# A change to a kernel

A Trainium2 kernel in Tile. Each change is traced through the code before it is run; then its result is given, and at the end why.

## The inputs

From the reference program:

~~~python
D_MODEL = 1024
BATCH = 1
SEQ = 2048
DEPTH = 1
MIX_WIDTH = 2 * D_MODEL
GDN_WIDTH = MIX_WIDTH // 2
MLSTM_WIDTH = MIX_WIDTH - GDN_WIDTH
GDN_HEADS = 8
GDN_DK = GDN_WIDTH // GDN_HEADS
GDN_DV = GDN_WIDTH // GDN_HEADS
MLSTM_HEADS = 8
MLSTM_DV = MLSTM_WIDTH // MLSTM_HEADS
MLSTM_DQK = MLSTM_DV // 2
CONV_K = 5
CHUNK = 64
RMS_EPS = 1e-6
L2_EPS = 1e-6
GDN_IN_SIZES = (GDN_WIDTH, GDN_WIDTH, GDN_WIDTH, GDN_WIDTH, 2 * GDN_HEADS, 2 * GDN_HEADS)
MLSTM_IN_SIZES = (MLSTM_HEADS * MLSTM_DQK, MLSTM_HEADS * MLSTM_DQK, MLSTM_WIDTH, MLSTM_WIDTH, MLSTM_WIDTH, 4 * MLSTM_HEADS)
GDN_IN = sum(GDN_IN_SIZES)
MLSTM_IN = sum(MLSTM_IN_SIZES)
IN_WIDTH = GDN_IN + MLSTM_IN
kernel_name = 'hybrid_gdn_mlstm_bidir_block'
_drawn_inputs = setup_inputs
def setup_inputs(seed: int = 0) -> dict:
    key = jax.random.key(seed)
    ks = jax.random.split(key, 16)
    f32 = jnp.float32
    x = jax.random.normal(ks[0], (BATCH, SEQ, D_MODEL), f32)
    norm_pre_w = 1.0 + 0.02 * jax.random.normal(ks[1], (DEPTH, D_MODEL), f32)
    w_in = jax.random.normal(ks[2], (DEPTH, D_MODEL, IN_WIDTH), f32) * (D_MODEL ** -0.5)
    gdn_conv_w = jax.random.normal(ks[3], (DEPTH, CONV_K, 3 * GDN_WIDTH), f32) * (CONV_K ** -0.5)
    gdn_a_log = jnp.log(jax.random.uniform(ks[4], (DEPTH, 2, GDN_HEADS), f32, 1.0, 16.0))
    dt = jnp.exp(jax.random.uniform(ks[5], (DEPTH, 2, GDN_HEADS), f32, float(np.log(1e-3)), float(np.log(1e-1))))
    gdn_dt_bias = dt + jnp.log(-jnp.expm1(-dt))
    gdn_norm_w = 1.0 + 0.02 * jax.random.normal(ks[6], (DEPTH, GDN_DV), f32)
    mlstm_conv_w = jax.random.normal(ks[7], (DEPTH, CONV_K, 2 * MLSTM_HEADS * MLSTM_DQK), f32) * (CONV_K ** -0.5)
    i_bias = 0.1 * jax.random.normal(ks[8], (DEPTH, 2, MLSTM_HEADS), f32)
    f_bias = jnp.linspace(3.0, 6.0, MLSTM_HEADS, dtype=f32) + 0.1 * jax.random.normal(ks[9], (DEPTH, 2, MLSTM_HEADS), f32)
    mlstm_gate_bias = jnp.concatenate([i_bias, f_bias], axis=1)
    mlstm_norm_w = 1.0 + 0.02 * jax.random.normal(ks[10], (DEPTH, MLSTM_WIDTH), f32)
    w_out = jax.random.normal(ks[11], (DEPTH, MIX_WIDTH, D_MODEL), f32) * (MIX_WIDTH ** -0.5)
    norm_post_w = 1.0 + 0.02 * jax.random.normal(ks[12], (DEPTH, D_MODEL), f32)
    return {'x': x, 'norm_pre_w': norm_pre_w, 'w_in': w_in, 'gdn_conv_w': gdn_conv_w,
            'gdn_a_log': gdn_a_log, 'gdn_dt_bias': gdn_dt_bias, 'gdn_norm_w': gdn_norm_w,
            'mlstm_conv_w': mlstm_conv_w, 'mlstm_gate_bias': mlstm_gate_bias, 'mlstm_norm_w': mlstm_norm_w,
            'w_out': w_out, 'norm_post_w': norm_post_w}
def setup_inputs(seed=0):
    import zlib
    import numpy as np
    out = dict(_drawn_inputs(seed))
    spreads = {}
    factors = {}
    for name, (base, spread) in spreads.items():
        noise = np.random.default_rng([zlib.crc32(name.encode()), seed]).standard_normal(out[name].shape)
        drawn = base * np.exp(spread * noise) if base else spread * noise
        out[name] = jnp.asarray(drawn.astype(out[name].dtype))
    for name, factor in factors.items():
        out[name] = (out[name] * factor).astype(out[name].dtype)
    return out
~~~

## The kernel

This version passes the check below. Parts that the changes do not touch are left out, as marked.

~~~python
from contextlib import ExitStack
import concourse.bass as bass
import concourse.tile as tile
from concourse import mybir
from concourse.masks import make_identity
from concourse._compat import with_exitstack
F32 = mybir.dt.float32
F32R = mybir.dt.float32r
AF = mybir.ActivationFunctionType
ALU = mybir.AluOpType
PSUM = bass.MemoryType.PSUM
DRAM = bass.MemoryType.DRAM
P = 128
TB = 512
# ... lines 15 to 37 left out
):
    nc = tc.nc
    S, D = x.shape[1], x.shape[2]
    H = D // P
    KC = D // P
    NC = S // P
    NB = S // TB
    CB = TB // P
    U = 2 * H
    GW = H * P
    M0 = 4 * GW + 4 * H
    QW = H * 64
    x2, out2, win, wout = x[0], out[0], w_in[0], w_out[0]
    const = ctx.enter_context(tc.tile_pool(name="const", bufs=1, reuse_waits="tile"))
# ... lines 52 to 65 stand in the diff
    acc_d = dram.tile([P, NC, D], F32, name="acc_d")
    ident = const.tile([P, P], F32, name="ident")
    make_identity(nc, ident)
    half = const.tile([P, CB], F32, name="half")
    nc.gpsimd.memset(half, 0.5)
    mhalf = const.tile([P, CB], F32, name="mhalf")
    nc.gpsimd.memset(mhalf, -0.5)
    npre = const.tile([P, KC], F32, name="npre")
# ... lines 74 to 79 left out
    def cvec(name, src, n):
        t = const.tile([P, n], F32, name=name)
        nc.sync.dma_start(out=t, in_=src.partition_broadcast(P))
# ... lines 83 to 99 left out
    def run(gen):
        for _ in gen:
            pass
    def lead(fill):
        for _ in range(6 * KC):
# ... lines 105 to 108 left out
    def weave(side, fill, n_side, n_fill, extra=iter(()), every=1):
        i = at = 0
        for share in side:
            i += 1
            share = share or 1
            at += share
            for _ in range(n_fill * at // n_side - n_fill * (at - share) // n_side):
                next(fill, None)
            if i % every == 0:
                next(extra, None)
        run(extra)
    def finish_block(pool, ps, tag, o, so, b, zslot, eps_col, gain):
# ... lines 121 to 132 left out
        nc.gpsimd.tensor_tensor(
            out=o, in0=o, in1=rs.unsqueeze(2).broadcast_to([P, CB, P]), op=ALU.mult
        )
        def rest():
            pt = ps.tile([P, TB], F32, tag=tag, name="pt")
# ... lines 138 to 150 left out
    with ExitStack() as p1:
        hpool = p1.enter_context(tc.tile_pool(name="hpool", bufs=1, reuse_waits="tile"))
        wpool = p1.enter_context(tc.tile_pool(name="wpool", bufs=4, reuse_waits="tile"))
        ps_a = p1.enter_context(tc.tile_pool(name="ps_a", bufs=3, space=PSUM, reuse_waits="tile"))
        ps_t = p1.enter_context(tc.tile_pool(name="ps_t", bufs=2, space=PSUM, reuse_waits="tile"))
        hh, hl = [], []
        for b in range(NB):
            hh.append(hpool.tile([P, KC, TB], F32R, name=f"hh{b}"))
            hl.append(hpool.tile([P, KC, TB], F32R, name=f"hl{b}"))
# ... lines 160 to 191 stand in the diff
            order += [[(i * GW + h * P, P)] for i in (1, 0, 2)]
        order += [[(3 * GW + h * P, P)] for h in range(NZ, H)]
        for i in range(H // 2):
            order += [[(M0 + QW + i * P, P)], [(M0 + 2 * QW + 2 * i * P, P)]]
            order += [[(M0 + i * P, P)], [(M0 + 2 * QW + (2 * i + 1) * P, P)]]
# ... lines 197 to 206 stand in the diff
        later = []
        def flush():
            now = later[:]
            later.clear()
# ... lines 211 to 216 stand in the diff
                for i, (l, r) in enumerate(((wh, hh), (wh, hl), (wl, hh))):
                    nc.tensor.matmul(
                        ps, l[:, k % KH, :], r[b][:, k, :],
                        start=(k == 0 and i == 0), stop=(k == KC - 1 and i == 2),
                    )
                    yield
            flush()
            return ps
        gdn = p1.enter_context(ExitStack())
        c1 = gdn.enter_context(tc.tile_pool(name="c1", bufs=1, reuse_waits="tile"))
        nG = c1.tile([P, U, NC], F32, name="nG")
        sc = c1.tile([P, U, NC], F32, name="sc")
# ... lines 229 to 232 left out
        def gdn_z(h, pool, bufs):
            w = take_w(3 * GW + h * P)
            for b in range(NB):
                ps = yield from project(w, b)
                zt = pool.tile([P, TB], F32, tag="tk", name="zt", bufs=bufs)
                nc.scalar.activation(out=zt, in_=ps, func=AF.Silu)
                nc.sync.dma_start(out=zg_d[h][:, b * TB : (b + 1) * TB], in_=zt)
        def gates(go, gs, psg):
# ... lines 241 to 257 left out
            ga = gs.enter_context(tc.tile_pool(name="ga", bufs=1, reuse_waits="tile"))
# ... lines 259 to 273 left out
            Y = ga.tile([P, 3 * U, NC], F32, name="Y")
# ... lines 275 to 365 left out
            for q in range(NB):
                for d, rhs in ((0, ident), (1, anti)):
# ... lines 368 to 386 left out
                    wait.append((mr, q, d))
                    if len(wait) > 1:
                        columns(*wait.pop(0))
            yield KC
            columns(*wait.pop(0))
# ... lines 392 to 422 left out
        with ExitStack() as st_:
            zpool = st_.enter_context(tc.tile_pool(name="zpool", bufs=1, reuse_waits="tile"))
            rstack = st_.enter_context(ExitStack())
            rp = rstack.enter_context(tc.tile_pool(name="rp", bufs=1, side="right", reuse_waits="tile"))
            grow = rp.tile([2 * NG, S], F32, name="grow")
            fill = chain([gdn_z(h, zpool, 3) for h in range(NZ)])
            with ExitStack() as xs_:
                xp = xs_.enter_context(tc.tile_pool(name="xp", bufs=2, reuse_waits="tile"))
                ps_x = xs_.enter_context(tc.tile_pool(name="ps_x", bufs=3, space=PSUM, reuse_waits="tile"))
                for src, n, dst in ((gdn_conv_w, n_gct, gcw), (mlstm_conv_w, n_mct, mcw)):
                    raw = xp.tile([5 * n, P], F32, tag="cwr", name="cwr")
                    nc.sync.dma_start(out=raw, in_=src[0].rearrange("k (t p) -> (k t) p", p=P))
                    pt = ps_t.tile([P, TB], F32, tag="tr", name="pt")
                    nc.tensor.transpose(pt[:, : 5 * n], raw, ident[: 5 * n, : 5 * n])
                    nc.vector.tensor_copy(out=dst, in_=pt[:, : 5 * n])
                for b in range(NB):
                    xs = []
                    for i in range(CB):
# ... lines 441 to 448 left out
                        )
                        rs = xp.tile([P, 1], F32, tag=f"rs{i}", name="rs")
                        nc.gpsimd.tensor_tensor(out=rs, in0=ss, in1=mhalf[:, 0:1], op=ALU.pow)
                        nc.vector.tensor_scalar(
                            out=xt, in0=xt, scalar1=rs, scalar2=None, op0=ALU.mult
# ... lines 454 to 459 stand in the diff
                        for i in range(CB):
                            nc.tensor.transpose(
                                pt[:, i * P : (i + 1) * P], xs[i][:, k * P : (k + 1) * P], ident
                            )
                        nc.scalar.activation(
                            out=hh[b][:, k, :], in_=pt, func=AF.Copy, scale=npre[:, k : k + 1]
                        )
                        nc.vector.scalar_tensor_tensor(
                            out=hl[b][:, k, :], in0=pt, scalar=npre[:, k : k + 1],
                            in1=hh[b][:, k, :].bitcast(F32), op0=ALU.mult, op1=ALU.subtract,
                        )
                    ps = ps_a.tile([P, TB], F32, tag="acc", name="acc")
                    for k, part in [(0, 0), (0, 1)] + [(k, i) for k in range(1, KC) for i in (1, 0)]:
                        n, h_ = (2 * NG, hh) if part == 0 else (NG, hl)
                        nc.tensor.matmul(
                            ps[:n], wg[k // KH][0][:, k % KH, :n], h_[b][:, k, :],
                            start=(k + part == 0), stop=(k == KC - 1 and part == 0),
                        )
                    nc.scalar.copy(out=grow[:, b * TB : (b + 1) * TB], in_=ps[: 2 * NG, :])
                    for _ in range(3 * KC + (b == NB - 1)):
                        next(fill, None)
# ... lines 481 to 488 left out
        def conv_tile(pool, c0, cw, n_ct, ct, place, consume):
# ... lines 490 to 504 left out
            for b in range(NB):
                ps = yield from project(w, b)
                raw = pool.tile([P, TB + 4], F32, tag="raw", name="raw", bufs=3)
# ... lines 508 to 528 left out
        def bcol(t, u, cs, w=P):
            return t[:, u, cs].unsqueeze(2).broadcast_to([P, cs.stop - cs.start, w])
        PB = CB
        gps = gdn.enter_context(ExitStack())
        ps_k = gps.enter_context(tc.tile_pool(name="ps_k", bufs=3, space=PSUM, reuse_waits="tile"))
        with tc.tile_pool(name="cpool", bufs=2, reuse_waits="tile") as cpool:
            def new_acc(b):
                return cpool.tile([P, TB], F32, tag="acc", name="cacc")
            def gdn_k(h):
                def consume(so, b):
                    cs = slice(b * CB, (b + 1) * CB)
# ... lines 540 to 554 left out
                    tk = cpool.tile([P, CB, P], F32, tag="tk", name="tk", bufs=3)
# ... lines 556 to 558 left out
            def gdn_q(h):
                kqs = {}
                dg = cpool.tile([P, 32, 2 * NC], F32, tag="dg", name="dg", bufs=1)
                def place(b):
                    kq = cpool.tile([P, 2, TB], F32, tag="kq", name="kq")
# ... lines 564 to 569 left out
                def consume(so, b):
                    kq = kqs.pop(b)
                    cs = slice(b * CB, (b + 1) * CB)
                    nc.sync.dma_start(
                        out=kv_d[h][:, cs, 3, :], in_=so.rearrange("p (c i) -> p c i", i=P)
                    )
                    pt = transposed(so)
                    e = ssq[:, h, cs]
                    sumsq(cpool, pt, e)
# ... lines 579 to 582 left out
                    for d in range(2):
                        u = d * H + h
                        e = cpool.tile([P, CB, P], F32, tag=f"E{d}", name="E")
# ... lines 586 to 589 left out
                        nc.gpsimd.tensor_tensor(out=e, in0=e, in1=bcol(nG, u, cs), op=ALU.add)
                        nc.gpsimd.affine_select(
                            out=e, in_=e, compare_op=ALU.is_ge, fill=NEG, base=0,
                            pattern=[[0, CB], [1 if d == 0 else -1, P]],
                            channel_multiplier=-1 if d == 0 else 1,
                        )
# ... lines 596 to 602 stand in the diff
                        c = b * CB + i
                        ts_ = slice(i * P, (i + 1) * P)
                        pk = ps_k.tile([P, 2, P], F32, tag="kk", name="pk")
                        nc.tensor.matmul(pk, kq[:, 1, ts_], kq[:, :, ts_], start=True, stop=True)
# ... lines 607 to 624 stand in the diff
                yield from conv_tile(cpool, h * P, gcw, n_gct, h, place, consume)
            def gdn_v(h):
                def consume(so, b):
                    cs = slice(b * CB, (b + 1) * CB)
                    pt = transposed(so)
                    tk = cpool.tile([P, CB, P], F32, tag="tk", name="tk", bufs=3)
                    nc.vector.tensor_tensor(out=tk, in0=pt, in1=bcol(nk, h, cs), op=ALU.mult)
                    nc.sync.dma_start(out=kv_d[h][:, cs, 2, :], in_=tk)
                yield from conv_tile(cpool, 2 * GW + h * P, gcw, n_gct, 2 * H + h, new_acc, consume)
            def gdn_head(h):
                yield from gdn_k(h)
                yield from gdn_q(h)
                yield from gdn_v(h)
            for h in range(H):
                run(gdn_head(h))
            flush()
        gdn.close()
        def macc(b):
            return mpool.tile([P, TB], F32, tag="acc", name="cacc")
        def m_k(i):
            def consume(so, b):
                cs = slice(b * CB, (b + 1) * CB)
                pt = transposed(so)
                nc.sync.dma_start(
                    out=mkq_d[i].rearrange("j p c s i -> (j p) c s i")[:, cs, 0, :],
                    in_=so.rearrange("p (c i) -> p c i", i=P),
# ... lines 651 to 657 stand in the diff
                            in1=bcol(wkc, d * H + h, cs, 64), op=ALU.mult,
                        )
                    nc.sync.dma_start(
                        out=mwv_d[h][:, cs, 0:P], in_=tk.rearrange("p c d k -> p c (d k)")
                    )
            yield from conv_tile(mpool, M0 + QW + i * P, mcw, n_mct, H // 2 + i, macc, consume)
# ... lines 664 to 683 stand in the diff
                pt = transposed(vt)
                tk = mpool.tile([P, CB, P + 1], F32, tag="raw", name="tv", bufs=3)
                nc.gpsimd.memset(tk[:, :, P : P + 1], 1.0)
                nc.vector.tensor_copy(out=tk[:, :, 0:P], in_=pt)
                nc.sync.dma_start(
                    out=mwv_d[h][:, b * CB : (b + 1) * CB, P : 2 * P + 1], in_=tk
                )
            w = take_w(M0 + 2 * QW + h * P)
            for b in range(NB):
                ps = yield from project(w, b)
                vt = mpool.tile([P, TB], F32, tag="acc", name="vt")
                nc.scalar.copy(out=vt, in_=ps)
                later.append(lambda vt=vt, b=b: consume(vt, b))
        def m_oz(h):
            sg = []
            w = take_w(M0 + 2 * QW + GW + h * P)
            for b in range(NB):
                ps = yield from project(w, b)
                sg.append(mpool.tile([P, TB], F32, tag="sg", name="sg", bufs=NB))
                nc.scalar.activation(out=sg[b], in_=ps, func=AF.Sigmoid)
            w = take_w(M0 + 2 * QW + 2 * GW + h * P)
            for b in range(NB):
                ps = yield from project(w, b)
                zt = mpool.tile([P, TB], F32, tag="zt", name="zt")
                nc.scalar.activation(out=zt, in_=ps, func=AF.Silu)
# ... lines 709 to 713 left out
        def diag_inverse(h):
            a = inv.tile([P, 32, 32], F32, tag="A", name="dg", bufs=1)
            nc.sync.dma_start(out=a, in_=dg_d[h])
            m = inv.tile([P, 32, 32], F32, tag="M", name="dw", bufs=1)
            nc.vector.transpose(out=flat(m), in_=flat(a))
            L = inv.tile([P, 32, 32], F32, tag="A", name="dl", bufs=1)
            nc.vector.tensor_tensor(out=L, in0=m, in1=m.rearrange("p a b -> p b a"), op=ALU.add)
            M = inv.tile([P, 32, 32], F32, tag="M", name="dm", bufs=1)
            Mf = flat(M)
            nc.vector.memset(Mf, 0.0)
            nc.vector.memset(Mf[:, ::33], 1.0)
            tmp = inv.tile([P, 16 * 16], F32, tag="tmp", name="tmp", bufs=1)
            yield
            for j in range(31):
                n, m_ = 31 - j, j + 1
                tv = tmp[:, : n * m_].rearrange("p (n m) -> p n m", m=m_)
                nc.vector.tensor_tensor(
                    out=tv, in0=L[:, j, j + 1 : 32].unsqueeze(2).broadcast_to([P, n, m_]),
                    in1=M[:, j : j + 1, 0:m_].broadcast_to([P, n, m_]), op=ALU.mult,
                )
                nc.vector.tensor_tensor(
                    out=M[:, j + 1 : 32, 0:m_], in0=M[:, j + 1 : 32, 0:m_], in1=tv,
                    op=ALU.subtract,
                )
                if j % 3 == 2:
                    yield
            S = inv.tile([P, 32, 32], F32, tag="A", name="ds", bufs=1)
            nc.scalar.activation(out=flat(S), in_=Mf, func=AF.Copy, scale=mfb[:, 0:1])
            nc.vector.scalar_tensor_tensor(
                out=S, in0=M.rearrange("p a b -> p b a"), scalar=mfb[:, 1:2], in1=S,
                op0=ALU.mult, op1=ALU.add,
            )
            inverted.append(S)
        def place_inverse():
            S = inverted.pop()
            nc.vector.transpose(out=flat(ZD), in_=flat(S))
# ... lines 750 to 831 stand in the diff
                        nc.tensor.matmul(ps[d][:, 0], kv[d][:, 0, :], st[d], start=True, stop=True)
                    for d, (u, c) in enumerate(us):
                        r[d] = sp.tile([P, P], F32, tag=f"r{d}", name="r", bufs=1)
                        nc.vector.scalar_tensor_tensor(
                            out=r[d], in0=ps[d][:, 0], scalar=neG[:, u, c : c + 1],
                            in1=kv[d][:, 2, :], op0=ALU.mult, op1=ALU.add,
                        )
                    yield SHARES[0]
                for d in range(2):
                    nc.tensor.matmul(ps[d][:, 1], uq[d][:, 1, :], r[d], start=True, stop=True)
                w = []
                for d, (u, c) in enumerate(us):
                    w.append(sp.tile([P, 2, P], F32, tag=f"w{d}", name="w", bufs=1))
                    tc_ = tail[:, u, c : c + 1]
                    if t < NC - 1 and d == 0:
                        nc.vector.tensor_scalar(
                            out=w[d][:, 1], in0=ps[d][:, 1], scalar1=tc_, scalar2=None, op0=ALU.mult
                        )
                    elif t < NC - 1:
                        nc.scalar.activation(
                            out=w[d][:, 1], in_=ps[d][:, 1], func=AF.Copy, scale=tc_
                        )
                for d in range(2):
                    if d == 0:
                        nc.scalar.copy(out=w[d][:, 0], in_=ps[d][:, 1])
# ... lines 857 to 864 left out
                for d, (u, c) in enumerate(us):
                    if t < NC - 1:
                        sn.append(sp.tile([P, P], F32, tag=f"S{d}", name="sn"))
# ... lines 868 to 878 left out
                st = sn
                while ready and ready[0][0] <= h * NC + t:
                    ready.pop(0)[1]()
                for d, c in enumerate(cs):
                    b = c // CB
                    if b not in ob:
                        ob[b] = sp.tile([P, CB, P], F32, tag="ob", name="ob", bufs=max(NB + 1, 4))
                        so[b] = sp.tile([P, CB], F32, tag="so", name="so", bufs=max(NB + 1, 4))
# ... lines 887 to 895 left out
                    else:
# ... lines 897 to 899 left out
                        nc.vector.tensor_tensor(out=oc, in0=oc, in1=po[:, d, 1], op=ALU.subtract)
                        junk = sp.tile([P, P], F32, tag="junk", name="junk", bufs=1)
                        nc.scalar.activation(
                            out=junk, in_=oc, func=AF.Square, accum_out=so[b][:, c % CB : c % CB + 1]
                        )
                    if left[b] == 0:
                        rest = finish_block(
                            sp, ps_t, "tr", ob[b], so[b], b, h,
                            ssq[:, h, b * CB : (b + 1) * CB], gnw,
                        )
                        ready.append((h * NC + t + 2, rest))
                yield SHARES[2]
            done.extend(ready)
        MC = 4
        with ExitStack() as st_:
            inv = st_.enter_context(tc.tile_pool(name="inv", bufs=1, reuse_waits="tile"))
            ps_m = st_.enter_context(tc.tile_pool(name="ps_m", bufs=3, space=PSUM, reuse_waits="tile"))
            mpool = st_.enter_context(tc.tile_pool(name="mpool", bufs=2, reuse_waits="tile"))
            AX = inv.tile([P, NC, 64], F32, name="AX")
            nc.gpsimd.memset(AX, 0.0)
            AXn = inv.tile([P, 2 * NC, 32], F32, name="AXn")
            ZD = inv.tile([P, 32, 2 * NC], F32, name="ZD")
            mfb = inv.tile([P, 2], F32, name="mfb")
            nc.vector.tensor_reduce(
                out=mfb, in_=ident.rearrange("p (b d c) -> p d b c", d=2, c=NC),
# ... lines 925 to 951 stand in the diff
            lp = st_.enter_context(tc.tile_pool(name="lp", bufs=4, side="right", reuse_waits="tile"))
            sp = st_.enter_context(tc.tile_pool(name="sp", bufs=2, reuse_waits="tile"))
            ps_s = st_.enter_context(tc.tile_pool(name="ps_s", bufs=2, space=PSUM, reuse_waits="tile"))
            ps_o = st_.enter_context(tc.tile_pool(name="ps_o", bufs=1, space=PSUM, reuse_waits="tile"))
            mpool = st_.enter_context(tc.tile_pool(name="npool", bufs=2, reuse_waits="tile"))
            fill = chain([m_oz(h) for h in range(H)])
            with tc.manual_schedule(engines={mybir.EngineType.PE}):
                lead(fill)
                weave(
                    chain([scan(h) for h in range(H)]), fill,
                    H * (sum(SHARES) * NC - SHARES[0]), (2 * H * NB * 3 - 6 - TAIL) * KC,
                )
                run(fill)
                flush()
                for _, f in done:
                    f()
                done.clear()
    with ExitStack() as p2:
        VW = P + 1
        DW = min(512, D)
        ND = D // DW
        NA = min(N_AHEAD, NC)
        wo = p2.enter_context(tc.tile_pool(name="wo", bufs=1, side="right", reuse_waits="tile"))
        cp = p2.enter_context(tc.tile_pool(name="cp", bufs=2, side="right", reuse_waits="tile"))
        def load_wo(pool, e, engines):
            a = pool.tile([P, D], F32R, name=f"woh{e}")
            b_ = pool.tile([P, D], F32R, name=f"wol{e}")
            for n in range(ND):
                ns = slice(n * DW, (n + 1) * DW)
                raw = cp.tile([P, DW], F32, tag="wr", name="wr", bufs=4)
# ... lines 982 to 987 left out
        def load_cat(pool, c, g):
            ch = pool.tile([P, H, P], F32R, tag=f"ch{g}", name="ch")
            cl = pool.tile([P, H, P], F32R, tag=f"cl{g}", name="cl")
            raw = cp.tile([P, H, P], F32, tag="ct", name="ct", bufs=1)
# ... lines 992 to 996 left out
        def product(po, parts, n, g, first, last):
            ch, cl = parts
            ns = slice(n * DW, (n + 1) * DW)
            for i in range(H):
                wh, wl = wos[g * H + i]
                for j, (l, r) in enumerate(((ch, wh), (ch, wl), (cl, wh))):
                    nc.tensor.matmul(
                        po, l[:, i, :], r[:, ns],
                        start=(first and i == 0 and j == 0), stop=(last and i == H - 1 and j == 2),
                    )
                    yield
        def ahead(ps):
# ... lines 1009 to 1011 left out
            for c in range(NA):
                nxt = load_cat(cp, c + 1, 0) if c + 1 < NA else None
                for n in range(ND):
                    po = ps.tile([P, DW], F32, tag="po", name="po")
                    yield from product(po, parts, n, 0, True, True)
                    a = cp.tile([P, DW], F32, tag="acc", name="acc")
                    nc.scalar.copy(out=a, in_=po)
                    nc.sync.dma_start(out=acc_d[:, c, n * DW : (n + 1) * DW], in_=a)
                parts = nxt
        with ExitStack() as st_:
            ms = st_.enter_context(tc.tile_pool(name="ms", bufs=2, reuse_waits="tile"))
            ps_m = st_.enter_context(tc.tile_pool(name="ps_m", bufs=1, space=PSUM, reuse_waits="tile"))
            ps_c = st_.enter_context(tc.tile_pool(name="ps_c", bufs=1, space=PSUM, reuse_waits="tile"))
            ps_q = st_.enter_context(tc.tile_pool(name="ps_q", bufs=2, space=PSUM, reuse_waits="tile"))
            ps_n = st_.enter_context(tc.tile_pool(name="ps_n", bufs=2, space=PSUM, reuse_waits="tile"))
            ps_o = st_.enter_context(tc.tile_pool(name="ps_o", bufs=2, space=PSUM, reuse_waits="tile"))
            Cs = [ms.tile([P, NC, 2, VW], F32, name=f"C{i}", bufs=1) for i in range(2)]
            for C in Cs:
                nc.vector.memset(C[0:64, 0, 0, :], 0.0)
# ... lines 1031 to 1036 stand in the diff
                def load(b):
                    wvs[h, b] = ms.tile([P, CB, P + VW], F32, tag="wv", name="wv", bufs=6)
                    nc.sync.dma_start(out=wvs[h, b], in_=mwv_d[h][:, b * CB : (b + 1) * CB, :])
                if h == 0:
                    for b in range(NB):
                        load(b)
                for t in range(NC):
# ... lines 1044 to 1059 left out
                            op0=ALU.mult, op1=ALU.add,
                        )
                    if t > 0:
                        nc.scalar.copy(out=C[64:128, t - 1, 1, :], in_=pc[64:128])
                    yield
            def weights(h, c):
# ... lines 1066 to 1076 stand in the diff
                        t = ms.tile([P, CB, P], F32, tag=f"rb{d}", name="rb")
                        nc.sync.dma_start(
                            out=t.rearrange("p c i -> p (c i)"),
                            in_=rv_d[d * H + h, bs].partition_broadcast(P),
                        )
                        nc.gpsimd.affine_select(
                            out=t, in_=t, compare_op=ALU.is_ge, fill=NEG, base=0,
# ... lines 1084 to 1086 left out
                        rb.append(t)
                    blk[h, b] = (kq, qe, rb)
                kq, qe, rb = blk[h, b]
                i = c % CB
                pq = ps_q.tile([P, P], F32, tag="pq", name="pq")
                nc.tensor.matmul(pq, kq[:, i, 0, :], kq[:, i, 1, :], start=True, stop=True)
                E = ms.tile([P, 2, P], F32, tag="E", name="E")
# ... lines 1094 to 1098 left out
                W = ms.tile([P, 2, P], F32, tag="W", name="W")
                nc.vector.scalar_tensor_tensor(
                    out=W, in0=E, scalar=0.125, in1=pq.unsqueeze(1).broadcast_to([P, 2, P]),
# ... lines 1102 to 1104 left out
            def core():
                items = [(h, NC - 1 - i) for h in range(H) for i in range(NC)]
                ready = []
# ... lines 1108 to 1110 left out
                for k, (h, c) in enumerate(items):
# ... lines 1112 to 1126 left out
                    if c % CB == CB - 1:
                        o = ms.tile([P, CB, P], F32, tag="o", name="o", bufs=3)
                        so = ms.tile([P, CB], F32, tag="so", name="so", bufs=3)
                    i = c % CB
                    qe, v = blk[h, b][1], wvs[h, b][:, i, P:]
# ... lines 1132 to 1158 left out
            fill = ahead(ps_o)
# ... lines 1160 to 1174 left out
        def finish_chunk(c, pos):
            cs = slice(c * P, (c + 1) * P)
# ... lines 1177 to 1190 left out
            for n in range(ND):
                ns = slice(n * DW, (n + 1) * DW)
# ... lines 1193 to 1232 left out
def kernel(**inputs):
# ... lines 1234 to 1240 left out
    for name in _INS:
        a = _np.ascontiguousarray(inputs[name])
        arrays[f"in_{name}_dram"] = a
        args.append(nc.dram_tensor(f"in_{name}_dram", a.shape, _mybir.dt.from_np(a.dtype), kind="ExternalInput").ap())
    dt = _mybir.dt.from_np(_np.dtype("float32"))
    args.append(nc.dram_tensor("out_0_dram", inputs["x"].shape, dt, kind="ExternalOutput").ap())
# ... lines 1247 to 1250 left out
~~~

## The check

Each version is built for the chip and then run in the instruction-level simulator with its race detector on. The run must end, and the outputs must be finite and agree with the reference within bounds. A version can fail by a data race, a semaphore race, a deadlock, NaN or inf, wrong values, a read of memory that it has not written, or a refusal by the build. The simulator fills memory that was never written with NaN and refuses most reads of bytes that still belong to an earlier tile. Tile gives a tile its slot at its first write; tiles of one tag take their slots in the order in which the code first writes them, while other ready work may be reordered; a deadlock over slots is found when the kernel is built. The race detector takes semaphore waits and drains, with what follows from them, as order. Queue order serves between TensorE's matmuls and transposes, except in the row-tile case below; on another engine it does not order a compute instruction's write after an earlier compute instruction's read, whatever the distance. It also counts as data races, when nothing orders them, two engines on one PSUM bank and 32-partition quadrant, reads included; two matmuls from different row tiles of one tiling mode into one bank and quadrant; and two Pool instructions in which different Q7 cores both read or both write the same 16 partitions, the cores being counted from each operand's start partition. A wait on an engine's compute instruction covers its earlier compute instructions. Most reads of SBUF or PSUM bytes last written under another tensor's name are refused, padding included.

## Change 1, to the kernel above

~~~diff
--- before.py
+++ after.py
@@ -52,14 +52,13 @@
     cstack = ctx.enter_context(ExitStack())
     cols = cstack.enter_context(tc.tile_pool(name="cols", bufs=1, reuse_waits="tile"))
     dram = ctx.enter_context(tc.tile_pool(name="dram", bufs=1, space=DRAM))
-    uq_d = [dram.tile([P, 2, NC, 2, P], F32, name=f"uq_d{h}") for h in range(H)]
+    uq_d = [dram.tile([P, 2, 2, NC, P], F32, name=f"uq_d{h}") for h in range(H)]
     kv_d = [dram.tile([P, NC, 4, P], F32, name=f"kv_d{h}") for h in range(H)]
     dg_d = [dram.tile([P, 32, 2 * NC], F32, name=f"dg_d{h}") for h in range(H)]
     zg_d = [dram.tile([P, S], F32, name=f"zg_d{h}") for h in range(2 * H)]
     cat_d = dram.tile([P, NC, 2 * H, P], F32, name="cat_d")
     grow_d = dram.tile([U, S], F32, name="grow_d")
     mkq_d = [dram.tile([2, 64, NC, 2, P], F32, name=f"mkq_d{i}") for i in range(H // 2)]
-    mqe_d = [dram.tile([2, 2, 64, S], F32, name=f"mqe_d{i}") for i in range(H // 2)]
     mwv_d = [dram.tile([P, NC, 2 * P + 1], F32, name=f"mwv_d{h}") for h in range(H)]
     rv_d = dram.tile([U, S], F32, name="rv_d")
     in_d = dram.tile([U, S], F32, name="in_d")
@@ -160,32 +159,6 @@
         NZ = H // 2
         KH = max(1, KC // 2)
         KR = max(1, KC // 4)
-        def load_w(segs):
-            halves = []
-            for k0 in range(0, KC, KH):
-                wh = wpool.tile([P, KH, P], F32R, tag="wh", name="wh")
-                n = sum(w for _, w in segs)
-                wl = wpool.tile([P, KH, P], F32R, tag="wl", name="wl") if n == P else None
-                for j0 in range(0, KH, KR):
-                    raw = wpool.tile([P, KR, P], F32, tag="wr", name="wr", bufs=2)
-                    o = 0
-                    for c0, w in segs:
-                        nc.sync.dma_start(
-                            out=raw[:, :, o : o + w],
-                            in_=win[(k0 + j0) * P : (k0 + j0 + KR) * P, c0 : c0 + w].rearrange(
-                                "(k p) c -> p k c", p=P
-                            ),
-                        )
-                        o += w
-                    js = slice(j0, j0 + KR)
-                    hi = wh[:, js, :n]
-                    lo = wl[:, js] if n == P else wh[:, js, n : 2 * n]
-                    nc.scalar.copy(out=hi, in_=raw[:, :, :n])
-                    nc.gpsimd.tensor_tensor(
-                        out=lo, in0=raw[:, :, :n], in1=hi.bitcast(F32), op=ALU.subtract
-                    )
-                halves.append((wh, wl))
-            return halves
         order = [[(4 * GW, 4 * H), (M0 + 2 * QW + 3 * GW, 4 * H)]]
         order += [[(3 * GW + h * P, P)] for h in range(NZ)]
         for h in range(H):
@@ -197,10 +170,46 @@
         for h in range(H):
             order += [[(M0 + 2 * QW + i * GW + h * P, P)] for i in (1, 2)]
         ready = []
+        def weights_in():
+            for segs in order:
+                halves = []
+                n = sum(w for _, w in segs)
+                for k0 in range(0, KC, KR):
+                    raw = wpool.tile([P, KR, P], F32, tag="wr", name="wr", bufs=2)
+                    o = 0
+                    for c0, w in segs:
+                        nc.sync.dma_start(
+                            out=raw[:, :, o : o + w],
+                            in_=win[k0 * P : (k0 + KR) * P, c0 : c0 + w].rearrange(
+                                "(k p) c -> p k c", p=P
+                            ),
+                        )
+                        o += w
+                    yield
+                    j0 = k0 % KH
+                    if j0 == 0:
+                        wh = wpool.tile([P, KH, P], F32R, tag="wh", name="wh")
+                        wl = (
+                            wpool.tile([P, KH, P], F32R, tag="wl", name="wl") if n == P else None
+                        )
+                        halves.append((wh, wl))
+                    js = slice(j0, j0 + KR)
+                    hi = wh[:, js, :n]
+                    lo = wl[:, js] if n == P else wh[:, js, n : 2 * n]
+                    nc.scalar.copy(out=hi, in_=raw[:, :, :n])
+                    nc.gpsimd.tensor_tensor(
+                        out=lo, in0=raw[:, :, :n], in1=hi.bitcast(F32), op=ALU.subtract
+                    )
+                    if k0 + KR == KC:
+                        ready.append((segs[0][0], halves))
+                    yield
+        incoming = weights_in()
+        def trickle():
+            next(incoming, None)
+            next(incoming, None)
         def take_w(c0):
-            while len(ready) < 2 and order:
-                segs = order.pop(0)
-                ready.append((segs[0][0], load_w(segs)))
+            while not ready:
+                trickle()
             at, w = ready.pop(0)
             assert at == c0
             return w
@@ -211,6 +220,7 @@
             for f in now:
                 f()
         def project(w, b):
+            trickle()
             ps = ps_a.tile([P, TB], F32, tag="acc", name="acc")
             for k in range(KC):
                 wh, wl = w[k // KH]
@@ -454,6 +464,9 @@
                         )
                         xs.append(xt)
                     if b == 0:
+                        next(incoming)
+                        while len(ready) < 2:
+                            trickle()
                         wg = take_w(4 * GW)
                     for k in range(KC):
                         pt = (ps_t, ps_x)[k % 2].tile([P, TB], F32, tag="tr", name="pt")
@@ -596,7 +609,7 @@
                         nc.scalar.activation(out=e, in_=e, func=AF.Exp)
                         E.append(e)
                     T2 = [
-                        cpool.tile([P, PB, 2, P], F32, tag="T2", name="T2", bufs=3)
+                        cpool.tile([P, 2, PB, P], F32, tag="T2", name="T2", bufs=3)
                         for _ in range(2)
                     ]
                     for i in range(PB):
@@ -607,18 +620,18 @@
                         for d in range(2):
                             u = d * H + h
                             nc.vector.scalar_tensor_tensor(
-                                out=T2[d][:, i], in0=pk, scalar=sc[:, u, c : c + 1],
+                                out=T2[d][:, :, i], in0=pk, scalar=sc[:, u, c : c + 1],
                                 in1=E[d][:, i].unsqueeze(1).broadcast_to([P, 2, P]),
                                 op0=ALU.mult, op1=ALU.mult,
                             )
                     for d in range(2):
-                        nc.sync.dma_start(out=uq_d[h][:, d, cs], in_=T2[d])
+                        nc.sync.dma_start(out=uq_d[h][:, d, :, cs], in_=T2[d])
                         at = d * NC + b * CB
                         for q in range(4):
                             qs = slice(q * 32, (q + 1) * 32)
                             nc.gpsimd.tensor_copy(
                                 out=dg[qs, :, at : at + CB],
-                                in_=T2[d][qs, :, 1, qs].rearrange("p c i -> p i c"),
+                                in_=T2[d][qs, 1, :, qs].rearrange("p c i -> p i c"),
                             )
                     if b == NB - 1:
                         nc.sync.dma_start(out=dg_d[h], in_=dg)
@@ -651,7 +664,7 @@
                 )
                 for j in range(2):
                     h, hs = 2 * i + j, slice(j * 64, (j + 1) * 64)
-                    tk = mpool.tile([P, CB, 2, 64], F32, tag="tk", name="tk", bufs=3)
+                    tk = mpool.tile([P, CB, 2, 64], F32, tag="tk", name="tk")
                     for d in range(2):
                         nc.vector.tensor_tensor(
                             out=tk[:, :, d, :], in0=pt[:, :, hs],
@@ -664,20 +677,10 @@
         def m_q(i):
             def consume(so, b):
                 cs = slice(b * CB, (b + 1) * CB)
-                bs = slice(b * TB, (b + 1) * TB)
                 nc.sync.dma_start(
                     out=mkq_d[i].rearrange("j p c s i -> (j p) c s i")[:, cs, 1, :],
                     in_=so.rearrange("p (c i) -> p c i", i=P),
                 )
-                for d in range(2):
-                    ib = mpool.tile([P, TB], F32, tag="ib", name="ib", bufs=3)
-                    u = d * H + 2 * i
-                    nc.sync.dma_start(
-                        out=ib,
-                        in_=in_d[u : u + 2, bs].unsqueeze(1).broadcast_to([2, 64, TB]),
-                    )
-                    nc.gpsimd.tensor_tensor(out=ib, in0=ib, in1=so, op=ALU.mult)
-                    nc.sync.dma_start(out=mqe_d[i][:, d, :, bs], in_=ib)
             yield from conv_tile(mpool, M0 + i * P, mcw, n_mct, i, macc, consume)
         def m_v(h):
             def consume(vt, b):
@@ -750,82 +753,127 @@
             nc.vector.transpose(
                 out=AXn.rearrange("p u x -> p x u"), in_=S.rearrange("p a b -> p b a")
             )
+        def place_ax():
             for b in range(4):
                 bs, at = slice(b * 32, (b + 1) * 32), b % 2 * 32
                 u = b // 2 * NC
                 nc.scalar.copy(out=AX[bs, :, at : at + 32], in_=AXn[bs, u : u + NC, :])
-        def merge(h):
-            def mm(o_, l, r):
-                nc.tensor.matmul(o_, l, r, start=True, stop=True)
-            for q in range(0, NC, MC):
-                qs = slice(q, q + MC)
-                Z = inv.tile([P, 2, MC, P], F32, tag="Z", name="Z", bufs=2)
-                nc.sync.dma_start(out=Z, in_=uq_d[h][:, :, qs, 1, :])
+        def mm(o_, l, r):
+            nc.tensor.matmul(o_, l, r, start=True, stop=True)
+        class Merge:
+            def __init__(self, s):
+                self.h, q = s // (NC // MC), s % (NC // MC) * MC
+                self.q, self.qs = q, slice(q, q + MC)
+                self.Z = inv.tile([P, 2, MC, P], F32, tag="Z", name="Z", bufs=4)
+                nc.sync.dma_start(out=self.Z, in_=uq_d[self.h][:, :, 1, self.qs, :])
+            def diagonal(self):
+                q = self.q
                 for b in range(4):
                     bs = slice(b * 32, (b + 1) * 32)
-                    for d in range(2):
-                        nc.gpsimd.tensor_copy(
-                            out=Z[bs, d, :, bs],
-                            in_=ZD[bs, :, d * NC + q : d * NC + q + MC].rearrange("p x c -> p c x"),
-                        )
-                F, B = Z[:, 0], Z[:, 1]
-                A, X, Y = AX[:, qs], AXn[:, qs], AXn[:, NC + q : NC + q + MC]
+                    nc.gpsimd.tensor_copy(
+                        out=self.Z[bs, :, :, bs],
+                        in_=ZD[bs].rearrange("p x (d c) -> p d c x", d=2)[:, :, self.qs],
+                    )
+            def first(self):
+                F, B, q = self.Z[:, 0], self.Z[:, 1], self.q
+                X, Y = AXn[:, self.qs], AXn[:, NC + q : NC + q + MC]
                 pv = ps_m.tile([P, MC, 32], F32, tag="mg", name="pv")
                 for c in range(MC):
                     mm(pv[32:64, c], F[0:32, c, 32:64], X[0:32, c])
                     mm(pv[0:32, c], B[32:64, c, 0:32], Y[32:64, c])
                     mm(pv[96:128, c], F[64:96, c, 96:128], X[64:96, c])
                     mm(pv[64:96, c], B[96:128, c, 64:96], Y[96:128, c])
-                yield
-                VV = inv.tile([P, MC, 32], F32, tag="VV", name="VV", bufs=1)
-                nc.scalar.mul(out=VV, in_=pv, mul=-1.0)
-                p1_ = ps_m.tile([P, 2, MC, 32], F32, tag="mg", name="p1_")
+                self.VV = inv.tile([P, MC, 32], F32, tag="VV", name="VV", bufs=1)
+                nc.scalar.mul(out=self.VV, in_=pv, mul=-1.0)
+            def second(self):
+                F, B, A, VV = self.Z[:, 0], self.Z[:, 1], AX[:, self.qs], self.VV
+                px = ps_m.tile([P, MC, 32], F32, tag="mg", name="p1_")
                 for c in range(MC):
-                    mm(p1_[0:32, 0, c], VV[32:64, c], F[32:64, c, 32:64])
-                    mm(p1_[32:64, 0, c], VV[0:32, c], B[0:32, c, 0:32])
-                    mm(p1_[64:96, 0, c], VV[96:128, c], F[96:128, c, 96:128])
-                    mm(p1_[96:128, 0, c], VV[64:96, c], B[64:96, c, 64:96])
-                p2_ = ps_m.tile([P, MC, 32], F32, tag="mg", name="p2_")
+                    mm(px[0:32, c], VV[32:64, c], F[32:64, c, 32:64])
+                    mm(px[32:64, c], VV[0:32, c], B[0:32, c, 0:32])
+                    mm(px[64:96, c], VV[96:128, c], F[96:128, c, 96:128])
+                    mm(px[96:128, c], VV[64:96, c], B[64:96, c, 64:96])
+                pa = ps_m.tile([P, MC, 32], F32, tag="mg", name="p2_")
                 for c in range(MC):
-                    mm(p2_[32:64, c], F[32:64, c, 32:64], VV[32:64, c])
-                    mm(p2_[64:96, c], B[64:96, c, 64:96], VV[64:96, c])
-                nc.vector.tensor_copy(out=A[32:64, :, 0:32], in_=p2_[32:64])
-                nc.vector.tensor_copy(out=A[64:96, :, 32:64], in_=p2_[64:96])
-                nc.scalar.copy(out=F[0:32, :, 32:64], in_=p1_[0:32, 0])
-                nc.scalar.copy(out=B[32:64, :, 0:32], in_=p1_[32:64, 0])
-                nc.scalar.copy(out=F[64:96, :, 96:128], in_=p1_[64:96, 0])
-                nc.scalar.copy(out=B[96:128, :, 64:96], in_=p1_[96:128, 0])
-                yield
+                    mm(pa[32:64, c], F[32:64, c, 32:64], VV[32:64, c])
+                    mm(pa[64:96, c], B[64:96, c, 64:96], VV[64:96, c])
+                nc.vector.tensor_copy(out=A[32:64, :, 0:32], in_=pa[32:64])
+                nc.vector.tensor_copy(out=A[64:96, :, 32:64], in_=pa[64:96])
+                nc.scalar.copy(out=F[0:32, :, 32:64], in_=px[0:32])
+                nc.scalar.copy(out=B[32:64, :, 0:32], in_=px[32:64])
+                nc.scalar.copy(out=F[64:96, :, 96:128], in_=px[64:96])
+                nc.scalar.copy(out=B[96:128, :, 64:96], in_=px[96:128])
+            def third(self):
+                F, B, A = self.Z[:, 0], self.Z[:, 1], AX[:, self.qs]
                 pv = ps_m.tile([P, MC, 64], F32, tag="mg", name="pv2")
                 for c in range(MC):
                     mm(pv[64:128, c], F[0:64, c, 64:128], A[0:64, c])
                     mm(pv[0:64, c], B[64:128, c, 0:64], A[64:128, c])
-                yield
-                V2 = inv.tile([P, MC, 64], F32, tag="V2", name="V2", bufs=1)
-                nc.scalar.mul(out=V2, in_=pv, mul=-1.0)
+                self.V2 = inv.tile([P, MC, 64], F32, tag="V2", name="V2", bufs=1)
+                nc.scalar.mul(out=self.V2, in_=pv, mul=-1.0)
+            def fourth(self):
+                F, B, V2 = self.Z[:, 0], self.Z[:, 1], self.V2
                 px = ps_m.tile([P, MC, 64], F32, tag="mg", name="px")
                 for c in range(MC):
                     mm(px[0:64, c], V2[64:128, c], F[64:128, c, 64:128])
                     mm(px[64:128, c], V2[0:64, c], B[0:64, c, 0:64])
                 nc.scalar.copy(out=F[0:64, :, 64:128], in_=px[0:64])
                 nc.scalar.copy(out=B[64:128, :, 0:64], in_=px[64:128])
-                nc.sync.dma_start(out=uq_d[h][:, :, qs, 1, :], in_=Z)
+                nc.sync.dma_start(out=uq_d[self.h][:, :, 1, self.qs, :], in_=self.Z)
+        def merges():
+            per = NC // MC
+            N = H * per
+            ms = {}
+            def at(s, part):
+                if 0 <= s < N:
+                    getattr(ms[s], part)()
+            ms[0] = Merge(0)
+            run(diag_inverse(0))
+            place_inverse()
+            at(0, "diagonal")
+            place_ax()
+            yield
+            side = iter(())
+            for s in range(N + 1):
+                if s % per == 0 and s // per + 1 < H:
+                    side = diag_inverse(s // per + 1)
+                at(s - 1, "third")
+                if s % per == 0 and 0 < s < N:
+                    place_ax()
+                at(s, "first")
+                if s + 1 < N:
+                    ms[s + 1] = Merge(s + 1)
+                if (s + 1) % per == 0 and s + 1 < N:
+                    run(side)
+                    place_inverse()
+                next(side, None)
+                next(side, None)
+                yield
+                at(s - 1, "fourth")
+                ms.pop(s - 1, None)
+                at(s, "second")
+                at(s + 1, "diagonal")
+                next(side, None)
+                next(side, None)
                 yield
         done = []
         LEAD = 240
         def scan(h):
             ob, so, left, ready = {}, {}, {}, done[:]
             done.clear()
-            st = [None, None]
+            st, pair = [None, None], [None, None]
             for t in range(NC):
-                cs, kv, uq, ps = (t, NC - 1 - t), [], [], []
+                cs, kv, ps = (t, NC - 1 - t), [], []
                 us = [(d * H + h, c) for d, c in enumerate(cs)]
                 for d, c in enumerate(cs):
                     kv.append(lp.tile([P, 4, P], F32, tag="kv", name="kv"))
                     nc.sync.dma_start(out=kv[d], in_=kv_d[h][:, c])
-                    uq.append(lp.tile([P, 2, P], F32, tag="uq", name="uq"))
-                    nc.sync.dma_start(out=uq[d], in_=uq_d[h][:, d, c])
+                    if t % 2 == 0:
+                        c0 = c - c % 2
+                        pair[d] = lp.tile([P, 2, 2, P], F32, tag="uq", name="uq")
+                        nc.sync.dma_start(out=pair[d], in_=uq_d[h][:, d, :, c0 : c0 + 2])
                     ps.append(ps_s.tile([P, 3, P], F32, tag="st", name="ps"))
+                uq = [pair[d][:, :, c % 2] for d, c in enumerate(cs)]
                 r = [kv[d][:, 2, :] for d in range(2)]
                 if t > 0:
                     for d in range(2):
@@ -925,27 +973,21 @@
                 axis=mybir.AxisListType.XY, op=ALU.add,
             )
             fill = chain(
-                [gdn_z(h, mpool, 3) for h in range(NZ, H)]
+                [gdn_z(h, mpool, 2) for h in range(NZ, H)]
                 + [
                     g_ for i in range(H // 2)
                     for g_ in (m_k(i), m_v(2 * i), m_q(i), m_v(2 * i + 1))
                 ]
             )
-            ns = 4 * NC // MC
+            ns = 2 * (H * NC // MC + 1)
             n = ((H - NZ + 2 * H) * NB * 3) * KC - LEAD
             with tc.manual_schedule(engines={mybir.EngineType.PE}):
                 inverted = []
-                run(diag_inverse(0))
-                place_inverse()
+                side = merges()
+                next(side)
                 for _ in range(LEAD):
                     next(fill, None)
-                for h in range(H):
-                    weave(
-                        merge(h), fill, ns, n * (h + 1) // H - n * h // H,
-                        diag_inverse(h + 1) if h + 1 < H else iter(()),
-                    )
-                    if inverted:
-                        place_inverse()
+                weave(side, fill, ns, n)
                 run(fill)
                 flush()
         with ExitStack() as st_:
@@ -1031,6 +1073,9 @@
                 nc.vector.memset(C[64:128, NC - 1, 1, :], 0.0)
                 nc.gpsimd.memset(C[0:64, :, 1, :], 0.0)
                 nc.gpsimd.memset(C[64:128, :, 0, :], 0.0)
+            kqs = [ms.tile([P, CB, 2, P], F32, name=f"kq{i}", bufs=1) for i in range(2)]
+            for kq in kqs:
+                nc.gpsimd.memset(kq[64:128, :, 0, :], 0.0)
             wvs, blk = {}, {}
             def states(h):
                 C = Cs[h % 2]
@@ -1066,11 +1111,18 @@
                 b = c // CB
                 if c % CB == CB - 1:
                     bs = slice(b * TB, (b + 1) * TB)
-                    kq = ms.tile([64, CB, 2, P], F32, tag="kq", name="kq")
-                    nc.sync.dma_start(out=kq, in_=mkq_d[h // 2][h % 2][:, b * CB : (b + 1) * CB])
+                    kq = kqs[(h * NB + b) % 2]
+                    src = mkq_d[h // 2][h % 2][:, b * CB : (b + 1) * CB]
+                    nc.sync.dma_start(out=kq[0:64], in_=src)
+                    nc.sync.dma_start(out=kq[64:128, :, 1, :], in_=src[:, :, 1, :])
                     qe = ms.tile([P, TB], F32, tag="qe", name="qe")
                     nc.sync.dma_start(
-                        out=qe, in_=mqe_d[h // 2][h % 2].rearrange("d p n -> (d p) n")[:, bs]
+                        out=qe,
+                        in_=in_d[h : h + H + 1 : H, bs].unsqueeze(1).broadcast_to([2, 64, TB]),
+                    )
+                    nc.gpsimd.tensor_tensor(
+                        out=qe.rearrange("p (c i) -> p c i", i=P),
+                        in0=qe.rearrange("p (c i) -> p c i", i=P), in1=kq[:, :, 1, :], op=ALU.mult,
                     )
                     rb = []
                     for d in range(2):
~~~

### Trace

Constants: KC=8, KH=4, KR=2, NC=16, NB=4, CB=PB=4, MC=4, H=8.

1. Hunks.
- `uq_d` becomes [P,2,2,NC,P]; `mqe_d` goes.
- `load_w` becomes the generator `weights_in` (tags wr, wh, wl), driven by `trickle` from `take_w`, `project` and block 0.
- `T2` becomes [P,2,PB,P]; its write, store and `dg` copy are re-indexed.
- `tk` in `m_k` drops to 2 slots; the `ib` product in `m_q` goes.
- `place_ax` is split off; `merge` becomes `Merge` plus the pipeline `merges` (Z bufs=4, PSUM tag mg, VV, V2, AX, AXn, ZD).
- `scan` loads `uq` in chunk pairs.
- `gdn_z` gets bufs 2; new `ns`, one `weave`.
- `kqs`: two 128-partition tiles; `qe` is formed in `weights`.

2. Weight trickle. Is a weight slot requested before its previous readers are issued? Each set has 4 parts of two yields. At b==0, `next(incoming)` issues DMA 0 of set 0. Each trickle then converts part p and issues DMA p+1. Eight trickles make sets 0 and 1 ready, with DMA 0 of set 2 issued. `wg` takes set 0.
- wh has 4 slots, two per set; set k+2 reuses set k's.
- Set k is taken, its four `project` calls trickle four times and convert set k+1. `take_w` finds it ready.
- The start has one set of extra lead: taking set 1 empties `ready`, and its four projects convert set 2. So while set k is projected, set k+1 is converted, into the slots of set k-1, whose matmuls are all issued, except at the start.

3. The start. Set 2's first wh tile takes slot 0, which is `wg[0][0]`, set 0's first half. `wg` is read by the gate matmuls of every block b=0..3. The fill advances `3*KC + (b == NB - 1)` = 24 steps per block. After b=0, the first `next(fill)` runs `take_w` (set 1) and `project(w, 0)`, whose `trickle()` runs `wh = wpool.tile(...)` for set 2 and `nc.scalar.copy(out=hi, ...)`. That write needs slot 0, released only after the gate matmul of b=3. Those matmuls need `hh[1..3]`, written by `nc.scalar.activation` on the same ScalarE, later in the code. Is this a cycle? First writes of tiles of the same tag are bound to code order; other ready work may be reordered, so the copy can be placed after b=3. No `manual_schedule` is printed around this part.
- What waits behind it: raw slots (wr, bufs=2) and set 2's later parts. Set 1's four projects and the x path use other tags: xp tiles, "tr", "acc", "tk".
- acc order: gate 0, z(0,0), gate 1, z(0,1), gate 2, z(0,2), gate 3, z(0,3). All use sets 0 and 1, already converted. Set 2 is first read after gate 3.
- For comparison, the old `take_w` popped set 0 with 2 ready, then at set 1 found one ready and loaded all of set 2 at that same point. The wait itself closes on the acc order: nothing that gate 3 needs depends on set 2. No cycle. wl: set 0 takes none (n=64), so it has room.

4. Later sets under `manual_schedule` on PE. The last `project` of set k converts the final part of k+1; slots of k-1 are free in PE order. After the last set, `next(incoming, None)` absorbs the end. `conv_tile` lines 490 to 504 are left out.

5. `T2` and `uq_d`. `T2[d][:, :, i]` is [P,2,P], matching `pk`. The store `uq_d[h][:, d, :, cs]` is [P,2,4,P]. `T2[d][qs, 1, :, qs]` is [32,4,32] in c,i order, as the rearrange expects. Z loads `[:, :, 1, qs, :]` = [P,2,4,P]. Consistent.

6. `scan` pairs. d=0: t=0 loads chunks 0,1; t=1 uses c%2=1. d=1: t=0 has c=15, c0=14, uses index 1; t=1 has c=14, index 0; t=14 has c=1, c0=0; t=15 index 0. `pair[d][:, :, c % 2]` is [P,2,P]. Two live tiles per pair of trips in 4 slots. Growth is 4 KiB per partition; Z grows 8 KiB against 6+ KiB of `ib` and one `tk` slot removed. The total cannot be formed.

7. `merges` data order, per=4, N=32.
- `diagonal(s+1)` reads ZD. At s=3, `run(side); place_inverse()` writes ZD for head 1 after `diagonal(3)` (issued at s=2) and before `diagonal(4)`.
- AXn is overwritten at s=3 after `first(3)`; `first(4)` reads head 1. `place_ax` for head 0 read it earlier.
- AX: at s=4, `third(3)` reads columns 12:16, then `place_ax` overwrites. `second(3)` came before `third(3)`; `second(4)` follows `place_ax`. Partitions 32:64 columns 0:32 and 64:96 columns 32:64 come from `second`; 0:32 columns 32:64 and 96:128 columns 0:32 keep the memset zero.
- `side` starts at s=0,4,…,24 and is exhausted at s=2,…,26, before the placements at s=3,…,27; at s=31 no placement is asked. Tag A: `a` of head 2 (s=4) follows the release of S at s=3.
- VV: written by `first(s)`, read by `second(s)`. V2: `third(s-1)`, then `fourth(s-1)`. One slot each suffices.
- Z live: s-1, s, s+1 of 4.
- mg: per trip pv2, pv, px, p1_, p2_, each evacuated in its own method, 3 banks.
- Yields: 33×2 = 66 = `2 * (128 // 4 + 1)`.
The arithmetic equals the old order per group.

8. PSUM row tiles. In `first`, the four matmuls per c write four distinct quadrants, and each quadrant always comes from the same row tile (quadrant 1 from rows 0:32 for every c). `second`, `third` and `fourth` keep that mapping. Across tiles that reuse a bank, the new writes wait on the ScalarE or VectorE evacuation, which waited on the last earlier matmul. `px` is read by ScalarE only, `pa` by VectorE only.

9. `diagonal` on Pool. Output `Z[bs,:,:,bs]` is [32,2,4,32], input "p d c x" sliced on c is [32,2,4,32]: three free dims each, both starting at partition 32b. Could two of these Pool copies share 16 partitions through different cores? Among these copies, the four cover disjoint partitions, and consecutive groups with the same b start at the same partition, so their cores match. Whether the builder accepts three free dims for a Pool copy the Trainium skill does not say outright; its page "SBUF — State Buffer" describes a 4-D operand layout.

10. `kqs`. Partitions 0:64 are filled by DMA, `[64:128,:,1,:]` by the second DMA, `[64:128,:,0,:]` by the memset, which no DMA touches. The matmul contracts 128 rows, the upper 64 being 0 × finite q. `qe` rows: `in_d[h : h+9 : 8]` = rows h, H+h, i.e. (d p), equal to the old `mqe_d[h//2][h%2]` layout d,p times q of head h. Blocks run b=3,2,1,0, so parity alternates 1,0,1,0 across heads. Overwriting a `kq` is correct if block b+2's matmuls precede it in code: all are issued inside `weights(h, c)` for earlier items.
- Pool cores: the memset starts at partition 64, so cores counted from its start write 64:128; the `tensor_tensor` only reads `kq`, from partition 0. On `kq` that is a write and a read, on disjoint columns; but the `tensor_tensor` also writes `qe`, from partition 0, so both instructions write 64:128 through different cores, and the two must be ordered. The read also waits on the DMA.

11. `tk` in mpool: `m_k` and `gdn_z` both use 2 slots now, each drained by its DMA.

12. No fault is certain on the printed lines. The riskiest new accesses are set 2's copy into the `wg` slot, closed because gate 3 needs only sets 0 and 1, and the AX overwrite, closed by `at(s - 1, "third")` standing before `place_ax()`. Residual risks are SBUF space and a slot deadlock at build. The forecast is a pass.

Verdict before the run: it passes the check (chance of passing: 66 in 100).

### Result

The version passed the check. It also gave the right result on a Trainium2 chip.

## Why change 1 passed

A near version failed with a data race:

~~~text
PsumBankConflict: PSUM bank conflict (core 0): PE WRITE(p12_8910) and the earlier PE WRITE(p12_8910) both use PSUM bank 7, partitions 32-63, and nothing orders them: the earlier instruction is PE instruction #3818 and engine PE is only synchronized with PE instructions through #3779. PSUM collision: two Tensor Engine matmuls from different row tiles (stationary operands at SBUF partitions 0 and 32, tiling mode 32x32) write the same PSUM bank quadrant (partitions 32-63 and 32-63) without ordering. The PE array runs different row tiles of one tiling mode concurrently; on trn2 this is NRT error 1004 (PSUM_COLLISION) at 4 or more fp32 columns per matmul and silently wrong sums at 1-2 columns.
[cut]
~~~

From that version to this one:

~~~diff
--- before.py
+++ after.py
@@ -788,19 +788,20 @@
             def second(self):
                 F, B, A, VV = self.Z[:, 0], self.Z[:, 1], AX[:, self.qs], self.VV
-                px = ps_m.tile([P, 2, MC, 32], F32, tag="mg", name="p12")
+                px = ps_m.tile([P, MC, 32], F32, tag="mg", name="p1_")
                 for c in range(MC):
-                    mm(px[0:32, 0, c], VV[32:64, c], F[32:64, c, 32:64])
-                    mm(px[32:64, 0, c], VV[0:32, c], B[0:32, c, 0:32])
-                    mm(px[64:96, 0, c], VV[96:128, c], F[96:128, c, 96:128])
-                    mm(px[96:128, 0, c], VV[64:96, c], B[64:96, c, 64:96])
+                    mm(px[0:32, c], VV[32:64, c], F[32:64, c, 32:64])
+                    mm(px[32:64, c], VV[0:32, c], B[0:32, c, 0:32])
+                    mm(px[64:96, c], VV[96:128, c], F[96:128, c, 96:128])
+                    mm(px[96:128, c], VV[64:96, c], B[64:96, c, 64:96])
+                pa = ps_m.tile([P, MC, 32], F32, tag="mg", name="p2_")
                 for c in range(MC):
-                    mm(px[32:64, 1, c], F[32:64, c, 32:64], VV[32:64, c])
-                    mm(px[64:96, 1, c], B[64:96, c, 64:96], VV[64:96, c])
-                nc.vector.tensor_copy(out=A[32:64, :, 0:32], in_=px[32:64, 1])
-                nc.vector.tensor_copy(out=A[64:96, :, 32:64], in_=px[64:96, 1])
-                nc.scalar.copy(out=F[0:32, :, 32:64], in_=px[0:32, 0])
-                nc.scalar.copy(out=B[32:64, :, 0:32], in_=px[32:64, 0])
-                nc.scalar.copy(out=F[64:96, :, 96:128], in_=px[64:96, 0])
-                nc.scalar.copy(out=B[96:128, :, 64:96], in_=px[96:128, 0])
+                    mm(pa[32:64, c], F[32:64, c, 32:64], VV[32:64, c])
+                    mm(pa[64:96, c], B[64:96, c, 64:96], VV[64:96, c])
+                nc.vector.tensor_copy(out=A[32:64, :, 0:32], in_=pa[32:64])
+                nc.vector.tensor_copy(out=A[64:96, :, 32:64], in_=pa[64:96])
+                nc.scalar.copy(out=F[0:32, :, 32:64], in_=px[0:32])
+                nc.scalar.copy(out=B[32:64, :, 0:32], in_=px[32:64])
+                nc.scalar.copy(out=F[64:96, :, 96:128], in_=px[64:96])
+                nc.scalar.copy(out=B[96:128, :, 64:96], in_=px[96:128])
             def third(self):
                 F, B, A = self.Z[:, 0], self.Z[:, 1], AX[:, self.qs]
~~~

The most fragile place is `Merge.second`, where two loops of 32×32 matmuls write the same PSUM partitions from different row tiles. Partitions 32:64 are written by `mm(px[32:64, c], VV[0:32, c], ...)`, with the stationary operand at partition 0. They are also written by `mm(pa[32:64, c], F[32:64, c, 32:64], ...)`, with it at partition 32.

The rule is in the Trainium skill, "PSUM — Partial Sum Buffer": different row tiles must not write one bank and quadrant at once, and software must keep them apart. The message states the same rule.

The line that keeps this right is `pa = ps_m.tile([P, MC, 32], F32, tag="mg", name="p2_")`. It is a second live tile and so a second bank, and inside each tile every quadrant has one row tile. The original `merge` had the same protection through `p1_` and `p2_`.

The near version packed both results into `p12`, as `px[32:64, 0, c]` and `px[32:64, 1, c]`. The message names that tile, partitions 32-63, and stationary operands at 0 and 32. It quotes no source lines, but only this pair fits. Each matmul writes 32 columns, which is in the range of error 1004; no chip run of that version is shown. Partitions 64:96 of `p12` have the same clash, rows 96:128 against rows 64:96, which the printed message does not report.

The trace in hindsight. The forecast was right. Step 8 examined the deciding rule but closed it with a false phrase: "`second`, `third` and `fourth` keep that mapping". In `second`, quadrant 32:64 is written from rows 0:32 for `px` and from rows 32:64 for `pa`. The protection is the separate `p2_` tile, which step 7 listed and step 8 credited only for its readers. Step 12 ranked two other accesses as riskiest. The counts in steps 2, 6 and 7 hold on recount. Step 3's 24 steps per block holds for b=0 to 2 only: at b=3 the term `(b == NB - 1)` makes it 25, and the extra step starts set 2 after gate 3, so its conclusion stands. Steps 4 and 10 rested partly on left-out lines of `conv_tile` and `core`. The result settles SBUF space, the slot wait on `wg`, and the Pool copy with three free dims.

To carry over. When small tiled matmuls are regrouped into PSUM tiles, list for each tile and 32-partition quadrant the start partition of every stationary operand. Two different starts in one tiling mode, writing one bank and quadrant with no wait or explicit drain between them, call for separate PSUM tiles.
